# A change to a kernel

A Trainium2 kernel in Tile for eight cores. Each change is traced through the code before it is run; then its result is given, and at the end why.

## The inputs

From the reference program:

~~~python
D_MODEL = 2048
BATCH = 1
SEQ = 1024
DEPTH = 1
D_MIX = D_MODEL
D_BRANCH = D_MIX // 4
RWKV_HEAD = 64
RWKV_HEADS = D_BRANCH // RWKV_HEAD
RWKV_LORA_W = 64
RWKV_LORA_A = 64
RWKV_GN_EPS = 64e-5
ATT_HEAD = 64
ATT_Q_HEADS = D_BRANCH // ATT_HEAD
ATT_KV_HEADS = 2
ATT_GROUP = ATT_Q_HEADS // ATT_KV_HEADS
WINDOW = 128
ATT_BLOCK = WINDOW
NEG_INF = -1e30
POOL_WINDOWS = (2, 4, 8, 16)
POOL_GROUPS = len(POOL_WINDOWS)
POOL_CH = D_BRANCH // POOL_GROUPS
SGU_CHUNK = 128
SGU_GROUPS = 4
SGU_CH = D_BRANCH // SGU_GROUPS
LN_EPS = 1e-5
NORM_EPS = 1e-6
A_COLS = 3 * D_BRANCH + RWKV_LORA_W + RWKV_LORA_A
B_COLS = D_BRANCH + 2 * ATT_KV_HEADS * ATT_HEAD
C_COLS = D_BRANCH
D_COLS = 2 * D_BRANCH
G_COLS = D_MIX
D_IN = A_COLS + B_COLS + C_COLS + D_COLS + G_COLS
SPLITS = (A_COLS, A_COLS + B_COLS, A_COLS + B_COLS + C_COLS, A_COLS + B_COLS + C_COLS + D_COLS)
kernel_name = 'hybrid_parallel_rwkv7_swa_pool_sgu'
_first_inputs = setup_float32
~~~

The reference program's inputs, by name, type and shape, before any split over the cores:

~~~text
x: bfloat16 [1, 1024, 2048]
pre_norm_w: bfloat16 [1, 2048]
post_norm_w: bfloat16 [1, 2048]
w_in: bfloat16 [1, 2048, 6016]
shift_mu: bfloat16 [1, 1664]
rwkv_w0: bfloat16 [1, 512]
rwkv_w_up: bfloat16 [1, 64, 512]
rwkv_a0: bfloat16 [1, 512]
rwkv_a_up: bfloat16 [1, 64, 512]
rwkv_k_k: bfloat16 [1, 512]
rwkv_k_a: bfloat16 [1, 512]
rwkv_r_k: bfloat16 [1, 8, 64]
rwkv_ln_w: bfloat16 [1, 512]
rwkv_ln_b: bfloat16 [1, 512]
attn_sinks: bfloat16 [1, 8]
pool_w: bfloat16 [1, 4, 128, 128]
pool_scale: bfloat16 [1, 512]
sgu_norm_w: bfloat16 [1, 512]
sgu_w: bfloat16 [1, 4, 128, 128]
sgu_b: bfloat16 [1, 4, 128]
w_out: bfloat16 [1, 2048, 2048]
~~~

## The kernel

This version passes the check below. Parts that the changes do not touch are left out, as marked.

~~~python
import numpy as np
import ml_dtypes
import concourse.bass as bass
from concourse import mybir
BF = mybir.dt.bfloat16
F32 = mybir.dt.float32
I32 = mybir.dt.int32
OP = mybir.AluOpType
AF = mybir.ActivationFunctionType
AX = mybir.AxisListType
MUL, ADD, SUB, MAX = OP.mult, OP.add, OP.subtract, OP.max
GROUPS = [list(range(8))]
H = slice(64, 128)
LO = slice(0, 64)
T = 1024
ORDERED = {mybir.EngineType.PE, mybir.EngineType.Pool, mybir.EngineType.SP, mybir.EngineType.DVE, mybir.EngineType.Activation}
CW = float(np.exp(-0.5))
class Clock:
# ... lines 19 to 27 left out
    def where(ap):
        es = mybir.dt.size(ap.dtype) if hasattr(mybir.dt, "size") else (4 if ap.dtype in (F32, I32) else 2)
        dims = list(ap.ap)
        try:
            st, n = int(dims[0][0]), int(dims[0][1])
# ... lines 33 to 76 left out
    def run(self, gens):
        live = [[g, None] for g in gens]
        while live:
            now = self.t["T"]
            best, when = None, 1e7
            for th in live:
                r = th[1]() if th[1] else 0.0
                if r <= now + 0.02:
                    best, when = th, now
                    break
                if r < when:
                    best, when = th, r
            assert best is not None, "no stage can go on"
            self.t["T"] = max(now, when)
            try:
                best[1] = next(best[0])
            except StopIteration:
                live.remove(best)
# ... lines 95 to 144 left out
def kernel(tc, ins, outs):
    nc = tc.nc
    clk = Clock()
    V, S, P, PE = Eng(nc.vector, "V", clk), Eng(nc.scalar, "A", clk), Eng(nc.gpsimd, "P", clk), Eng(nc.tensor, "T", clk)
# ... lines 149 to 158 left out
    with tc.manual_schedule(engines=ORDERED), pool_ctx as pool, wk_ctx as wk, mm_ctx as pmm, pk_ctx as pwk, \
# ... lines 160 to 162 left out
        def wt(shape, dt, tag):
            return wk.tile(shape, dt, name=tag, tag=tag)
# ... lines 165 to 167 left out
        banks = [pmm.tile([128, 512], F32, name=f"mm{i}") for i in range(4)]
        def on(*aps):
            return lambda: max(clk.ready(a) for a in aps)
        def eng(keys, *aps, slack=0.8):
            return lambda: max([clk.t[k] - slack for k in keys] + [clk.ready(a) for a in aps])
        def flag(*names):
            return lambda: max(flags.get(n, 1e8) for n in names)
        def both(*cs):
            return lambda: max(c() for c in cs)
        def mark(name, dt=0.0):
            flags[name] = max(clk.t.values()) + dt if dt else 0.0
# ... lines 179 to 183 left out
        def give(i):
            free[i] = clk.touch.get(banks[i][:].tensor.name, 0.0) + clk.LAT
# ... lines 186 to 190 left out
        arena = tl([128, 16384], BF, "arena")
# ... lines 192 to 197 left out
        ident = cns[:, 0:128]
        prew_b = tl([128, 16], BF, "prew_b")
        magic = tl([128, 4], F32, "magic")
# ... lines 201 to 209 left out
        wc = arena[:, 14336:16384].rearrange("p (a n) -> p a n", a=16)
# ... lines 211 to 215 left out
        def hold(dst, src):
            V.tensor_copy(out=dst, in_=src)
# ... lines 218 to 252 left out
        sk_b = tl([128, 1], BF, "sk_b")
# ... lines 254 to 257 left out
        sink = tl([128, 1], F32, "sink")
        nsink = tl([128, 1], F32, "nsink")
# ... lines 260 to 270 left out
        def rsqrt(dst, v, n, tag):
            a = wt([128, n], F32, "rsq_a" + tag)
            V.tensor_scalar(out=a[:].bitcast(I32), in0=v.bitcast(I32), scalar1=1, scalar2=None,
                            op0=OP.arith_shift_right)
            V.tensor_tensor(out=dst.bitcast(I32), in0=magic[:, 0:n], in1=a[:].bitcast(I32), op=SUB)
            for _ in range(2):
                yield eng("V", dst)
                V.tensor_tensor(out=a[:], in0=dst, in1=dst, op=MUL)
                V.scalar_tensor_tensor(out=a[:], in0=a[:], scalar=-0.5, in1=v, op0=MUL, op1=MUL)
                V.scalar_tensor_tensor(out=dst, in0=a[:], scalar=1.5, in1=dst, op0=ADD, op1=MUL)
        def rsqrt1(dst, v):
            a = wt([128, 2], F32, "rsq_1")
            V.tensor_scalar(out=a[:, 0:1].bitcast(I32), in0=v.bitcast(I32), scalar1=1, scalar2=None, op0=OP.arith_shift_right)
            V.tensor_tensor(out=dst.bitcast(I32), in0=magic[:, 0:1], in1=a[:, 0:1].bitcast(I32), op=SUB)
            V.tensor_scalar(out=a[:, 1:2], in0=v, scalar1=-0.5, scalar2=None, op0=MUL)
            for _ in range(2):
                V.tensor_scalar(out=a[:, 0:1], in0=dst, scalar1=a[:, 1:2], scalar2=dst, op0=MUL, op1=MUL)
                V.tensor_scalar(out=dst, in0=a[:, 0:1], scalar1=1.5, scalar2=dst, op0=ADD, op1=MUL)
        hq = tl([128, 8, 4, 4, 128], BF, "hq")
        hT = [arena[:, 12288 + 512 * i:12800 + 512 * i].rearrange("p (a n) -> p a n", a=4) for i in range(4)]
# ... lines 291 to 298 left out
        P.memset(loT[:, 0:2], 0.0)
        P.memset(kAll[H], 0.0)
        ssq = tl([128, 2], F32, "ssq")
        junk = arena[:, 4096:5120]
        act(out=junk[:], in_=x_own[:, 0:1024], func=AF.Square, accum_out=ssq[:, 0:1])
        junk2 = arena[:, 5120:6144]
        V.scalar_tensor_tensor(out=junk2[:], in0=x_own[:, 1024:2048], scalar=1.0, in1=x_own[:, 1024:2048],
                               op0=MUL, op1=MUL, accum_out=ssq[:, 1:2])
        ms = tl([128, 1], F32, "ms")
        V.tensor_scalar(out=ms[:], in0=ssq[:, 0:1], scalar1=ssq[:, 1:2], scalar2=2048e-6, op0=ADD, op1=ADD)
        rx = tl([128, 1], F32, "rx")
        rsqrt1(rx[:], ms[:])
        xs = arena[:, 2048:4096]
# ... lines 312 to 314 left out
        V.tensor_scalar(out=prew[:], in0=prew_b[:], scalar1=float(np.sqrt(2048.0)), scalar2=None, op0=MUL)
        for i in range(4):
            pt = ps((128, 4, 128), BF)
            for a in range(4):
                PE.transpose(out=pt[:, a, :], in_=xs[:, (4 * i + a) * 128:(4 * i + a + 1) * 128], identity=ident)
            if i % 2 == 0:
                V.tensor_tensor(out=hT[i][:], in0=pt[:],
                                in1=prew[:, 4 * i:4 * i + 4].unsqueeze(2).to_broadcast([128, 4, 128]), op=MUL)
            else:
                for a in range(4):
                    act(out=hT[i][:, a, :], in_=pt[:, a, :], func=AF.Copy, scale=prew[:, 4 * i + a:4 * i + a + 1])
        junk_ps = ps()
        for _ in range(9):
            PE.matmul(junk_ps[:], lhsT=ident, rhs=xs[:, 0:512], start=True, stop=True)
        shared = [hq[:], loT[:], kAll[:], vAll[:]] + [t[:] for t in st_rx + ba_rx + cd_rx + os_rx]
        with tc.collective(replica_groups=GROUPS, shared_outs=shared, sems=18) as cc:
# ... lines 331 to 334 left out
            for i in range(4):
                inc = bcast(hq[:, :, i], hT[i][:], sem[i], repeat="R p a f -> S p R a f")
                cc.wait_inc(sem[i], inc, acquire=[hq[:, :, i]])
            hold(wlo[0:1, 0, 0:1], hT[2][0:1, 0, 0:1])
            SY.dma_start(out=wlo[:], in_=w_in[:, :, 1536:1664])
            param_math()
            def lora():
# ... lines 342 to 345 left out
                S.copy(out=lo_s[:], in_=plo[:])
                loV = loT[:, 2:2 + T].rearrange("p (r f) -> p r f", r=8)
                i1 = bcast(loV, lo_s[:], sem[4], repeat="R p f -> S p R f")
                cc.wait_inc(sem[4], i1, acquire=[loV])
                hold(wkv[0:1, 0, 0:1], lo_s[0:1, 0:1])
            AR = tl([128, 2, 4, 2, 128], BF, "AR")
            P.memset(AR[LO, 0], 0.0)
            P.memset(AR[H, 1], 0.0)
            rmask = tl([128, 512], F32, "rmask")
            P.memset(rmask[:], 1.0)
            P.memset(rmask[:].rearrange("p (c t) -> p c t", c=4)[:, :, 0:1], 0.0)
            mz = tl([128, 3, 514], BF, "mz")
            P.memset(mz[H, :, 0:2], 0.0)
            qz = [tl([128, 512], BF, f"qz{p}") for p in range(2)]
            P.memset(qz[0][H], 0.0)
            P.memset(qz[1][H], 0.0)
            TM = tl([128, 8 * 192 + 64], BF, "TM")
            P.memset(TM[:, 1536:1600], 0.0)
            MT = tl([128, 8 * 64 + 64], BF, "MT")
            P.memset(MT[:], 0.0)
            S_all = tl([128, 8, 64], BF, "S_all")
            P.memset(S_all[:], 0.0)
            QS = tl([128, 1024], BF, "QS")
            P.memset(QS[H], 0.0)
            vn = tl([128, 64 + 4 * 64], BF, "vn")
            P.memset(vn[:, 0:64], 0.0)
            ones_b = tl([64, 512], BF, "ones_b")
            P.memset(ones_b[:], 1.0)
            cs = tl([64, 16 + T], F32, "cs")
            P.memset(cs[:, 0:16], 0.0)
# ... lines 376 to 380 left out
            par_rows = {0: H, 1: LO}
            z1 = tl([128, 3, 512], BF, "z1")
            def evac_z(i, p, src, eng):
                rows = src[1]
                for dst, sc in ((z1[par_rows[p], i, :], hp[rows, 4 + i:5 + i]), (mz[par_rows[p], i, 1:513], par[rows, i:i + 1])):
                    if eng is S:
                        act(out=dst, in_=src[0], func=AF.Copy, scale=sc)
                    else:
                        V.tensor_scalar(out=dst, in0=src[0], scalar1=sc, scalar2=None, op0=MUL)
            a_rk, a_qv = banks[0:2], banks[2:4]
            def first(ws, q):
                for a_, w_, p_ in ws:
                    for k in range(4 * q, 4 * q + 4):
                        mmk(a_, w_, k, p_)
            f_rk = [(a_rk[p], wg["rk"], p) for p in range(2)]
            f_qv = [(a_qv[p], wg["qv"], p) for p in range(2)]
            def own_kv():
# ... lines 398 to 401 left out
                k_s = kvs[LO, 0:1024].rearrange("p (a n) -> p a n", a=8)
                for g in range(2):
                    S.copy(out=k_s[:, 4 * g:4 * g + 4, :], in_=pk_[64 * g:64 * g + 64, :].unsqueeze(1).to_broadcast([64, 4, 128]))
# ... lines 405 to 408 left out
                V.tensor_copy(out=v_s[:].rearrange("p (g s) f -> p g s f", g=2),
                              in_=pv_[:].rearrange("p (g f) -> p g f", g=2).unsqueeze(2).to_broadcast([128, 2, 4, 64]))
                kV = kAll[LO]
                vV = vAll[:].rearrange("p (r f) -> p r f", r=8)
                i2 = bcast(kV, k_s[:], sem[5], rearrange="R p S f -> S p R f")
                cc.wait_inc(sem[5], i2, acquire=[kV])
                i3 = bcast(vV, v_s[:], sem[6], rearrange="R p S f -> S p R f")
# ... lines 416 to 423 left out
            wload(wg["cd"][:, :, 0:64], 3968 + 1024, 64)
            wload(wg["cd"][:, :, 64:128], 3968 + 1536, 64)
            wcsel = bass.ds((pid // 2) * 128 + 2432, 128)
            SY.dma_start(out=wc[:], in_=w_in[:, :, wcsel])
# ... lines 428 to 431 left out
            wload(wg["cu"][:, :, 64:128], 2944, 64)
            SY.dma_start(out=sk_b[:], in_=ins["attn_sinks"][0, bass.ds(pid, 1)].partition_broadcast(128))
# ... lines 434 to 442 left out
            SY.dma_start(out=sgb[H], in_=ins["sgu_b"][0, 0].partition_broadcast(64))
# ... lines 444 to 446 left out
            def composite():
                V.scalar_tensor_tensor(out=plw[:], in0=plw[:], scalar=0.5, in1=psb[:], op0=MUL, op1=MUL)
                wcT = wt([128, 16, 128], BF, "big4")
                for i in range(2):
                    bk = yield from take()
                    pt = bfv(bk).rearrange("p (a n) -> p a n", a=8)
# ... lines 453 to 459 stand in the diff
                    give(bk)
                for i in range(2):
                    bk = yield from take()
                    yield on(wcT[:, 8 * i:8 * i + 8, :])
                    pt = banks[bk][:].rearrange("p (a n) -> p a n", a=8)
                    for a in range(8):
                        PE.matmul(pt[:, a, :], lhsT=wcT[:, 8 * i + a, :], rhs=plw[:], start=True, stop=True)
                    yield eng("A", pt)
                    S.copy(out=wg["cu"][:, 8 * i:8 * i + 8, 0:64], in_=pt[:])
                    give(bk)
            def out_params():
                V.tensor_copy(out=rk2[LO, 1:2], in_=rk2[H, 0:1])
                V.tensor_scalar(out=par[:, 8:10], in0=par_c[:], scalar1=0.5, scalar2=None, op0=MUL)
                V.tensor_scalar(out=lnw_b[:], in0=lnw_b[:], scalar1=0.5, scalar2=None, op0=MUL)
            def sgu_setup():
                V.tensor_scalar(out=sgb[H], in0=sgb[H], scalar1=0.5, scalar2=None, op0=MUL)
                swT = tl([128, 128], BF, "swT")
                bk = yield from take()
                pt = bfv(bk)[:, 0:128]
                PE.transpose(out=pt, in_=swr[:], identity=ident)
                yield eng("V", pt)
                V.tensor_tensor(out=swT[:], in0=pt, in1=cns[:, 8 * 128:9 * 128], op=MUL)
                give(bk)
                return swT
            def lora_shift():
                tlo = arena[:, 0:1024]
                d1 = arena[:, 1024:2048]
                V.tensor_scalar(out=tlo[:], in0=loT[:, 2:2 + T], scalar1=hp[:, 7:8], scalar2=None, op0=MUL)
                V.tensor_scalar(out=d1[:], in0=loT[:, 1:1 + T], scalar1=par[:, 3:4], scalar2=None, op0=MUL)
                V.tensor_tensor(out=tlo[:], in0=tlo[:], in1=d1[:], op=ADD)
                act(out=tlo[LO], in_=tlo[LO], func=AF.Tanh)
# ... lines 491 to 494 left out
            sg = {}
            def gate(name, p):
                bk = yield from take()
                a = banks[bk]
# ... lines 499 to 505 stand in the diff
                s = tl([128, 512], BF, f"sg{name}{p}")
                V.scalar_tensor_tensor(out=s[:], in0=th[:], scalar=1.0, in1=a[:], op0=ADD, op1=MUL)
                give(bk)
                sg[name, p] = s
                mark(("sg", name, p))
# ... lines 511 to 514 left out
            def rwkv_pre(tlo):
# ... lines 516 to 518 left out
                tw = arena[:, 5632:6656].bitcast(F32)
                act(out=tw[:], in_=px[:], func=AF.Tanh, scale=0.5, bias=hp[:, 0:1])
# ... lines 521 to 524 left out
                act(out=ta[:], in_=px[:], func=AF.Tanh, scale=0.5, bias=hp[:, 1:2])
                V.tensor_scalar(out=tw[:], in0=tw[:], scalar1=-0.5 * CW, scalar2=-0.5 * CW, op0=MUL, op1=ADD)
                L = arena[:, 3584:4608].bitcast(F32)
                V.tensor_tensor_scan(out=L[:], data0=rmask[:], data1=tw[:], initial=0.0, op0=MUL, op1=ADD)
                Lc = arena[:, 4608:5632].bitcast(F32)
                V.tensor_tensor(out=c4(Lc[:]), in0=c4(L[:]), in1=c4(L[:])[:, :, 63:64].to_broadcast([128, 4, 128]), op=SUB)
                V.tensor_tensor(out=tw[:], in0=Lc[:], in1=tw[:], op=SUB)
                return ta, tw, L, Lc
            def rwkv_exp(ta, tw, L, Lc):
                E, Ei, Em = [arena[:, 2048 + 512 * n:2560 + 512 * n] for n in range(3)]
                act(out=Em[:], in_=tw[:], func=AF.Exp)
                act(out=Ei[:], in_=Lc[:], func=AF.Exp, scale=-1.0)
                act(out=E[:], in_=Lc[:], func=AF.Exp)
                D1 = wt([64, 8], F32, "D1")
                F = wt([64, 8], F32, "F")
                for p in range(2):
                    act(out=D1[:, 4 * p:4 * p + 4], in_=c4(L[par_rows[p]])[:, :, 63], func=AF.Exp)
                    act(out=F[:, 4 * p:4 * p + 4], in_=c4(Lc[par_rows[p]])[:, :, 127], func=AF.Exp)
                return ta, E, Ei, Em, F, D1
            zrows = ((0, a_rk, LO), (1, a_rk, H), (2, a_qv, H))
            def rwkv_z(w_):
                i, a_, rows = zrows[w_]
                for p in range(2):
                    evac_z(i, p, (a_[p][rows], rows), V if i == 1 else S)
            def rwkv_zadd(i):
                V.tensor_copy(out=mz[LO, i, 0:1], in_=mz[H, i, 512:513])
                V.tensor_tensor(out=z1[:, i, :], in0=z1[:, i, :], in1=mz[:, i, 0:512], op=ADD)
            def ev_q():
                for p in range(2):
                    S.copy(out=qz[p][LO], in_=a_qv[p][LO])
            def rwkv(pre):
                ta, E, Ei, Em, F, D1 = pre
                rr, kk = z1[:, 0, :], z1[:, 1, :]
                k0 = arena[:, 6656:7168]
                V.tensor_scalar(out=k0[:], in0=kk, scalar1=par[:, 6:7], scalar2=None, op0=MUL)
                SQ = wt([128, 512], BF, "SQ")
                act(out=SQ[:], in_=kk, func=AF.Square, scale=par[:, 6:7])
                ga = arena[:, 7168:7680]
                V.tensor_scalar(out=ga[:], in0=ta[:], scalar1=0.5, scalar2=0.5, op0=MUL, op1=ADD)
                kf = arena[:, 7680:8192]
                V.tensor_scalar(out=kf[:], in0=ta[:], scalar1=hp[:, 2:3], scalar2=hp[:, 3:4], op0=MUL, op1=ADD)
# ... lines 566 to 575 left out
                P.tensor_tensor(out=RK[:], in0=rr, in1=kf[:], op=MUL)
# ... lines 577 to 584 left out
                V.tensor_scalar(out=rss[:], in0=pss[:, 0].rearrange("q p c -> q (p c)"), scalar1=1e-24, scalar2=None, op0=MAX)
# ... lines 586 to 591 left out
                V.tensor_tensor(out=F[:, 0:7], in0=F[:, 0:7], in1=D1[:, 1:8], op=MUL)
                NT = wt([128, 8, 128], BF, "NT")
                AM = wt([128, 8, 384], BF, "AM")
                rk.update(Bt=Bt, Kt=Kt, AM=AM, bon=bon)
                for c in range(8):
                    pa = ps()
                    cc_ = slice(128 * (c % 4), 128 * (c % 4) + 128)
                    ar = AR[:, c // 4, c % 4].rearrange("p a t -> p (a t)")
                    PE.matmul(pa[:, 0:256], lhsT=Bt[:, cc_], rhs=ar, start=True, stop=True)
                    PE.matmul(pa[:, 256:512], lhsT=Kt[:, cc_], rhs=ar, start=True, stop=True)
# ... lines 602 to 607 stand in the diff
                def prep(l):
                    if l > 6:
                        return
                    if l:
                        Yf[l] = wk.tile([128, 8, 128], BF, name="Yf", tag="Yf", bufs=3)
                        P.memset(Yf[l][:].rearrange("p c t -> p (c t)").rearrange("p (n h b) -> p n h b", h=2, b=1 << l)[:, :, 1, :], 0.0)
                    NL[l] = wk.tile([128, 8, 128], BF, name="NL", tag="NL", bufs=3)
                    (V if l < 2 else P).tensor_tensor(out=NL[l][:], in0=NT[:], in1=mask(l), op=MUL)
                for l in range(2):
# ... lines 617 to 623 stand in the diff
                    py = ps((128, 4, 128))
                    for c in range(4):
                        PE.matmul(py[:, c, :], lhsT=NL[0][:, 4 * p + c, :], rhs=ident, start=True, stop=False)
                        PE.matmul(py[:, c, :], lhsT=ident, rhs=ident, start=False, stop=True)
                    if p:
                        V.tensor_copy(out=X[:, 4 * p:4 * p + 4, :], in_=py[:])
                    else:
                        S.copy(out=X[:, 4 * p:4 * p + 4, :], in_=py[:])
                prep(2)
                for l in range(1, 7):
# ... lines 634 to 643 left out
                    for p in range(2):
                        yield on(X[:, 4 * p:4 * p + 4, :], NL[l][:])
                        for c in range(4):
                            PE.matmul(pcols(py[p], 0, c), lhsT=NL[l][:, 4 * p + c, :], rhs=cols(X[:, 4 * p + c, :], 0), start=True, stop=True)
                        if p:
                            V.tensor_copy(out=cols4(Yf[l], p, 0), in_=half_bank(py[p], 0))
                        else:
                            S.copy(out=cols4(Yf[l], p, 0), in_=half_bank(py[p], 0))
                    prep(l + 2)
                    for p in range(2):
                        yield on(Yf[l][:, 4 * p:4 * p + 4, :], XT[:, 4 * p:4 * p + 4, :])
                        if l < 6:
                            for c in range(4):
                                g = 4 * p + c
                                PE.matmul(pcols(py[p], 256, c), lhsT=ident, rhs=cols(X[:, g, :], 0), start=True, stop=False)
                                PE.matmul(pcols(py[p], 256, c), lhsT=XT[:, g, :], rhs=cols(Yf[l][:, g, :], 0), start=False, stop=True)
                            if p:
                                V.tensor_copy(out=cols4(X, p, 0), in_=half_bank(py[p], 256))
                            else:
                                S.copy(out=cols4(X, p, 0), in_=half_bank(py[p], 256))
                        pxt = ps()
                        for c in range(4):
                            g = 4 * p + c
                            if p:
                                PE.matmul(pcols(pxt, 0, c), lhsT=ident, rhs=cols(XT[:, g, :], 1), start=True, stop=False)
                            PE.matmul(pcols(pxt, 0, c), lhsT=Yf[l][:, g, :], rhs=cols(XT[:, g, :], 1), start=not p, stop=True)
                        if p:
                            S.copy(out=cols4(XT, p, 1), in_=half_bank(pxt, 0))
# ... lines 672 to 678 stand in the diff
                    q = slice(4 * p, 4 * p + 4)
                    pw = ps((128, 4, 128))
                    yield on(XT[:, q, :], WR[:, q, :])
                    for c in range(4):
                        PE.matmul(pw[:, c, :], lhsT=XT[:, 4 * p + c, :], rhs=WR[:, 4 * p + c, :], start=True, stop=True)
                    V.tensor_tensor(out=W[:, q, :], in0=pw[:], in1=rss[:, q].unsqueeze(2).to_broadcast([128, 4, 128]), op=MUL)
                for p in range(2):
                    q = slice(4 * p, 4 * p + 4)
                    yield on(W[:, q, :])
                    pmg = ps((128, 4, 128))
                    for c in range(4):
                        g = 4 * p + c
                        o = g * 192
                        PE.matmul(pmg[:, c, 0:64], lhsT=W[:, g, :], rhs=tmx[:, g, 0:64], start=True, stop=True)
                        PE.matmul(pmg[:, c, 64:128], lhsT=TM[:, o:o + 128], rhs=W[:, g, 64:128], start=True, stop=False)
# ... lines 694 to 700 stand in the diff
                    V.tensor_tensor(out=c4(QS[LO, 512 * p:512 * p + 512]), in0=c4(pq[LO]), in1=AR[par_rows[p], p, :, 1, :], op=ADD)
                rk["W"] = W
# ... lines 703 to 716 stand in the diff
                TMv = TM[:, 0:1536].rearrange("q (p c n) -> q p c n", p=2, c=4)
                tmx = rk["tmx"] = TM[:, 0:1536].rearrange("q (c n) -> q c n", c=8)
                half = {0: slice(64, 128), 1: slice(0, 64)}
                b3 = yield from take()
                pt3 = bfv(b3)[:, 0:512].rearrange("p (c t) -> p c t", c=4)
                for c in range(4):
                    PE.transpose(out=pt3[:, c, :], in_=vv[:, 128 * c:128 * c + 128], identity=ident)
                yield eng("A", pt3)
                for p in range(2):
                    S.copy(out=TMv[:, p, :, 128:192], in_=pt3[:, :, half[p]])
                give(b3)
                b4 = yield from take()
                yield on(TMv[:, :, :, 128:192])
                pav = banks[b4][:].rearrange("p (c n) -> p c n", c=8)
                for c in range(8):
                    PE.matmul(pav[:, c, :], lhsT=AM[:, c, 128:256], rhs=tmx[:, c, 128:192], start=True, stop=True)
                yield eng("A", pav)
                S.copy(out=WR[:, :, 64:128], in_=pav[:])
                give(b4)
                b1 = yield from take()
                pt1 = bfv(b1).rearrange("p (i c t) -> p i c t", i=2, c=4)
                for i, t_ in enumerate((Bt, Kt)):
                    for c in range(4):
                        PE.transpose(out=pt1[:, i, c, :], in_=t_[:, 128 * c:128 * c + 128], identity=ident)
                    yield None
                for p in range(2):
                    yield eng("A", pt1)
                    for i in range(2):
                        S.copy(out=TMv[:, p, :, 64 * i:64 * i + 64], in_=pt1[:, i, :, half[p]])
                give(b1)
                b2 = yield from take()
                pt2 = bfv(b2).rearrange("p (c t) -> p c t", c=8)
                for c in range(8):
                    PE.transpose(out=pt2[:, c, :], in_=AR[:, c // 4, c % 4, 0, :], identity=ident)
                for p in range(2):
                    yield eng("A", pt2)
                    act(out=WR[:, 4 * p:4 * p + 4, 0:64], in_=pt2[:, 4 * p:4 * p + 4, half[p]], func=AF.Copy, scale=-1.0)
                give(b2)
                mark("tok")
                bonv = rk["bonv"] = wt([128, 8, 64], BF, "bonv")
                P.tensor_tensor(out=bonv[:], in0=tmx[:, :, 128:192], in1=bon[:].unsqueeze(2).to_broadcast([128, 8, 64]), op=MUL)
            def rwkv_out(p):
                yield flag("tok", ("S", p))
                W, AM, tmx, bonv = rk["W"], rk["AM"], rk["tmx"], rk["bonv"]
                yield on(S_all[:, 4 * p + 3, :])
                pyy = ps((128, 4, 64))
                for c in range(4):
                    g = 4 * p + c
                    PE.matmul(pyy[:, c, :], lhsT=AM[:, g, 0:128], rhs=W[:, g, 64:128], start=True, stop=False)
                    PE.matmul(pyy[:, c, :], lhsT=AM[:, g, 256:384], rhs=tmx[:, g, 128:192], start=False, stop=False)
                    PE.matmul(pyy[:, c, :], lhsT=QS[:, 128 * g:128 * g + 128], rhs=S_all[:, g, :], start=False, stop=True)
                yv = wt([128, 4, 64], F32, f"yv{p}")
                S.copy(out=yv[:], in_=pyy[:])
                ysq = wt([128, 4, 64], F32, f"ysq{p}")
                act(out=ysq[:], in_=pyy[:], func=AF.Square)
                st = wt([128, 3, 4], F32, f"gst{p}")
                yield eng("V", yv[:])
                V.tensor_reduce(out=st[:, 0, :], in_=yv[:], axis=AX.X, op=ADD)
                V.tensor_scalar(out=st[:, 0, :], in0=st[:, 0, :], scalar1=1.0 / 64, scalar2=None, op0=MUL)
                yield eng("V", ysq[:])
                V.tensor_reduce(out=st[:, 1, :], in_=ysq[:], axis=AX.X, op=ADD)
                V.tensor_tensor(out=st[:, 2, :], in0=st[:, 0, :], in1=st[:, 0, :], op=MUL)
                yield eng("V")
                V.scalar_tensor_tensor(out=st[:, 1, :], in0=st[:, 1, :], scalar=1.0 / 64, in1=st[:, 2, :], op0=MUL, op1=SUB)
                V.tensor_scalar(out=st[:, 1, :], in0=st[:, 1, :], scalar1=0.0, scalar2=64e-5, op0=MAX, op1=ADD)
                rs = wt([128, 4], F32, f"grs{p}")
                yield from rsqrt(rs[:], st[:, 1, :], 4, str(p))
                V.scalar_tensor_tensor(out=st[:, 0, :], in0=st[:, 0, :], scalar=-1.0, in1=rs[:], op0=MUL, op1=MUL)
                yield eng("A", st[:])
                ynt = wt([128, 4, 64], BF, f"ynt{p}")
                for c in range(4):
                    if c % 2:
                        V.tensor_scalar(out=ynt[:, c, :], in0=yv[:, c, :], scalar1=rs[:, c:c + 1], scalar2=st[:, 0, c:c + 1], op0=MUL, op1=ADD)
                    else:
                        act(out=ynt[:, c, :], in_=yv[:, c, :], func=AF.Identity, scale=rs[:, c:c + 1], bias=st[:, 0, c:c + 1])
                yield eng("V", ynt[:])
                V.tensor_tensor(out=ynt[:], in0=ynt[:], in1=lnw_b[:].unsqueeze(1).to_broadcast([128, 4, 64]), op=MUL)
                V.tensor_tensor(out=yab[p][:, :, 64:128], in0=ynt[:], in1=bonv[:, 4 * p:4 * p + 4, :], op=ADD)
                yield flag(("att", p), ("sg", "ba", p))
                yield on(yab[p][:])
                pyt = ps((128, 512), BF)[:]
                for c in range(4):
                    PE.transpose(out=pyt[:, 128 * c:128 * c + 128], in_=yab[p][:, c, :], identity=ident)
                V.scalar_tensor_tensor(out=ba_src[p][:, :, 0, :], in0=c4(pyt), scalar=par[:, 8:9], in1=c4(sg["ba", p][:]), op0=ADD, op1=MUL)
                dup(ba_src[p])
                a2a("ba", p, 11 + p)
                mark(("barx", p), 2.5)
                yield flag(("barx", p), ("po2", p))
# ... lines 805 to 811 stand in the diff
                    bk = yield from take()
                    bks.append(bk)
                    pp = banks[bk][:].rearrange("p (j n) -> p j n", j=2)
                    bb = btab[:, 0:2, :] if (p == 0 and i == 0) else btab[:, 1:3, :]
                    for j in range(2):
                        b = 4 * p + 2 * i + j
                        q = qz[p][:, 128 * (2 * i + j):128 * (2 * i + j) + 128]
                        PE.matmul(pp[:, j, :], lhsT=ident, rhs=bb[:, j, :], start=True, stop=False)
                        if b == 0:
                            PE.matmul(pp[:, j, 0:128], lhsT=q, rhs=kAll[:, 0, :], start=False, stop=False)
                            PE.matmul(pp[:, j, 128:256], lhsT=q, rhs=kAll[:, 0, :], start=False, stop=True)
                        else:
                            PE.matmul(pp[:, j, :].rearrange("p (a t) -> p a t", a=2), lhsT=q, rhs=kAll[:, b - 1:b + 1, :], start=False, stop=True)
                    yield eng("V", pp)
                    V.tensor_reduce(out=m[:, 2 * i:2 * i + 2], in_=pp[:], axis=AX.X, op=MAX)
                nm = wt([128, 4], F32, "att_nm")
                V.tensor_scalar(out=nm[:], in0=m[:], scalar1=-0.125, scalar2=nsink[:], op0=MUL, op1=OP.min)
                sm = wt([128, 4], F32, "att_sm")
                pe_ = wt([128, 4, 256], BF, "att_p")
                for b in range(4):
                    yield eng("A", nm[:])
                    act(out=pe_[:, b, :], in_=banks[bks[b // 2]][:, 256 * (b % 2):256 * (b % 2) + 256], func=AF.Exp, scale=0.125, bias=nm[:, b:b + 1], accum_out=sm[:, b:b + 1])
                    if b % 2:
# ... lines 835 to 840 stand in the diff
                for b in range(4):
                    for j in range(2):
                        PE.transpose(out=ptp[:, 2 * b + j, :], in_=pe_[:, b, 128 * j:128 * j + 128], identity=ident)
                pT = wt([128, 8, 128], BF, "att_pT")
                for h in range(2):
                    yield eng("A", ptp)
                    S.copy(out=pT[:, 4 * h:4 * h + 4, :], in_=ptp[:, 4 * h:4 * h + 4, :])
                give(bk)
                yield eng("V", es[:])
                V.tensor_tensor(out=sm[:], in0=sm[:], in1=es[:], op=ADD)
                V.reciprocal(out=sm[:], in_=sm[:])
                V.tensor_scalar(out=sm[:], in0=sm[:], scalar1=0.5, scalar2=None, op0=MUL)
                bk = yield from take()
                po = banks[bk][:, 0:256].rearrange("p (b n) -> p b n", b=4)
                yield on(pT[:])
# ... lines 856 to 864 left out
                V.tensor_tensor(out=yab[p][:, :, 0:64], in0=po[:], in1=sm[:].unsqueeze(2).to_broadcast([128, 4, 64]), op=MUL)
                give(bk)
                mark(("att", p))
            def dv_proj():
                for g in range(8):
# ... lines 870 to 905 stand in the diff
                for k in range(16):
                    mmk(a, wg["cu"], k, p)
# ... lines 908 to 916 stand in the diff
                yield eng("V")
                d = wt([64, 512], F32, "pd")
                lag = cs[:, bass.ds((16 + 512 * p) - (2 << (pidV // 2)), 512)]
                V.tensor_tensor(out=d[:], in0=cs[:, cur], in1=lag, op=SUB)
                if p == 0:
                    V.tensor_tensor(out=d[:, 0:16], in0=d[:, 0:16], in1=ctab[LO, 1:17], op=MUL)
                yield eng("V")
                yc = mz[LO, p, 0:512]
                V.scalar_tensor_tensor(out=yc[:], in0=d[:], scalar=ctab[LO, 0:1], in1=a[LO], op0=MUL, op1=SUB)
                give(bk)
# ... lines 927 to 939 stand in the diff
                for p in range(2):
                    yield flag(("cdrx", p), ("att", 0), ("att", 1), ("sg", "ba", p))
                    yield from outp("cd", p, True, False)
                    mark(("po2", p))
            def stage_gate():
                for n_, p in (("cd", 0), ("cd", 1), ("ba", 0), ("ba", 1)):
                    yield from gate(n_, p)
            def stage_attn():
                yield from attn(0)
                yield from attn(1)
            def dfin(p, gv, gu, yc, swT):
                yield eng("V")
# ... lines 952 to 970 stand in the diff
                for b in range(4):
                    PE.matmul(pd[:, 128 * b:128 * b + 128], lhsT=vn[:, 64 * b:64 * b + 128], rhs=swT[:], start=True, stop=True)
                yield eng("V", pd[:])
                yd = wt([128, 512], BF, "jk")
                V.scalar_tensor_tensor(out=c4(yd[H]), in0=c4(pd[H]), scalar=par[H, 9:10],
                                       in1=sgb[H].unsqueeze(1).to_broadcast([64, 4, 128]), op0=MUL, op1=ADD)
                give(bk)
                V.tensor_tensor(out=cd_src[p][H, :, 0, :], in0=c4(yd[H]), in1=c4(gu[H]), op=MUL)
                dup(cd_src[p])
            def a2a(nm, p, s):
                src = (ba_src if nm == "ba" else cd_src)[p]
                dst = (ba_rx if nm == "ba" else cd_rx)[p]
                inc = bcast(dst[:], src[:].rearrange("p j d t -> p (j d) t"), sem[s], rearrange="R p S f -> S p R f")
                cc.wait_inc(sem[s], inc, acquire=[dst[:]])
            po2 = {}
            def outp(nm, p, first, last):
                rx_ = (ba_rx if nm == "ba" else cd_rx)[p]
                if first:
                    po2[p] = []
                    for h in range(2):
                        po2[p].append(banks[(yield from take())])
# ... lines 992 to 996 left out
            def fin(p):
                os_ = wt([128, 2], F32, "os")
                zp = wg["cd" if p else "qv"][:].rearrange("p a n -> p (a n)")[:, 1024:2048]
                yield on(po2[p][0][:], po2[p][1][:])
# ... lines 1001 to 1004 left out
                inc = bcast(os_rx[p][:], os_[:], sem[13 + p], repeat="R p f -> S p R f")
                cc.wait_inc(sem[13 + p], inc, acquire=[os_rx[p][:]])
                t = wt([128, 8, 2], F32, "ost")
                V.tensor_tensor(out=t[:], in0=os_rx[p][:], in1=ctab[:, 17:25].unsqueeze(2).to_broadcast([128, 8, 2]), op=MUL)
                v = wt([128, 1], F32, "osv")
                V.tensor_reduce(out=v[:], in_=t[:].rearrange("p r k -> p (r k)"), axis=AX.X, op=ADD)
                V.tensor_scalar(out=v[:], in0=v[:], scalar1=1.0 / 2048, scalar2=1e-6, op0=MUL, op1=ADD)
# ... lines 1012 to 1014 left out
                V.scalar_tensor_tensor(out=o[:], in0=zp[:], scalar=r[:], in1=xres[p][:], op0=MUL, op1=ADD)
                inc = bcast(o_rx[p][:], o[:], sem[15 + p], repeat="R p f -> S p R f")
# ... lines 1017 to 1019 left out
            wo = {}
            def wo_load(nm, lo, hi):
                wo[nm] = arena[:, (0 if nm == "ba" else 8192):(8192 if nm == "ba" else 16384)].rearrange("p (r n) -> p r n", r=8)
                for hs, base in ((LO, lo), (H, hi)):
                    SY.dma_start(out=wo[nm][hs], in_=ins["w_out"][0, base:base + 512, :].rearrange("(r p) n -> p r n", p=64))
# ... lines 1025 to 1031 stand in the diff
                for p in range(2):
                    t = wg["rk"][:].rearrange("p a n -> p (a n)")[:, 1024 * p:1024 * p + 1024]
                    SY.dma_start(out=t[:], in_=ins["x"][0, bass.ds((pid // 2) * 128 + 512 * p, 128),
                                                       bass.ds((pid % 2) * 1024, 1024)])
                    xres.append(t)
                wo_load("ba", 512, 0)
# ... lines 1038 to 1051 left out
            rw = rwkv(pre)
            next(rw)
            own_kv()
            dv_proj()
            gvb = wt([128, 8, 64], F32, "gvb")
# ... lines 1057 to 1060 stand in the diff
~~~

## The check

Each version is built for the chip and then run in the instruction-level simulator with its race detector on. The run must end, and the outputs must be finite and agree with the reference within bounds. A version can fail by a data race, a semaphore race, a deadlock, NaN or inf, wrong values, a read of memory that it has not written, or a refusal by the build. The simulator fills memory that was never written with NaN and refuses most reads of bytes that still belong to an earlier tile. Tile gives a tile its slot at its first write; tiles of one tag take their slots in the order in which the code first writes them, while other ready work may be reordered; a deadlock over slots is found when the kernel is built.

## Change 1, to the kernel above

~~~diff
--- before.py
+++ after.py
@@ -453,7 +453,7 @@
                     for a in range(8):
                         PE.transpose(out=pt[:, a, :], in_=wc[:, 8 * i + a, :], identity=ident)
                     if i:
-                        mark("wc")
+                        wo_load("cd", 1024, 1536)
                     for a in range(0, 8, 4):
                         yield eng("A", pt)
                         S.copy(out=wcT[:, 8 * i + a:8 * i + a + 4, :], in_=pt[:, a:a + 4, :])
@@ -499,7 +499,7 @@
                 for k in range(16):
                     mmk(a, wg[name], k, p)
                     yield None
-                yield both(flag("gelu"), eng("A", a[:]))
+                yield eng("A", a[:])
                 th = rmask[:].bitcast(BF)[:, 512 * p:512 * p + 512]
                 act(out=th[:], in_=a[:], func=AF.Tanh, scale=0.5)
                 yield eng("V", th)
@@ -602,6 +602,8 @@
                     act(out=NT[:, c, :], in_=pa[:, 0:128], func=AF.Copy, scale=rss[:, c:c + 1])
                     V.tensor_tensor(out=AM[:, c, :], in0=pa[:, 128:512], in1=cns[:, 1024:1408], op=MUL)
                     yield eng("V", slack=0.8)
+                    if c == 5:
+                        mark("scores")
                 def mask(l):
                     return cns[:, 128 * (l + 1):128 * (l + 2)].unsqueeze(1).to_broadcast([128, 8, 128])
                 Yf, NL = {}, {}
@@ -617,7 +619,7 @@
                     prep(l)
                 X = wt([128, 8, 128], BF, "X")
                 XT = wt([128, 8, 128], BF, "XT")
-                mark("scores")
+                mark("AM")
                 V.tensor_tensor(out=XT[:], in0=NL[0][:], in1=ident.unsqueeze(1).to_broadcast([128, 8, 128]), op=ADD)
                 yield on(NL[0][:])
                 for p in range(2):
@@ -672,7 +674,8 @@
                         else:
                             V.tensor_tensor(out=cols4(XT, p, 1), in0=half_bank(pxt, 0), in1=cols4(XT, p, 1), op=ADD)
                 W = wt([128, 8, 128], BF, "W")
-                GF = wt([64, 8, 64], F32, "GF")
+                GF = wt([128, 8, 64], BF, "GF")
+                P.memset(GF[H], 0.0)
                 yield flag("tok")
                 WR, tmx = rk["WR"], rk["tmx"]
                 for p in range(2):
@@ -694,7 +697,7 @@
                         PE.matmul(pmg[:, c, 64:128], lhsT=TM[:, o + 64:o + 192], rhs=tmx[:, g, 128:192], start=False, stop=True)
                     V.tensor_tensor(out=MT[LO, 256 * p:256 * p + 256].rearrange("p (c n) -> p c n", c=4), in0=pmg[LO, :, 0:64],
                                     in1=ident[LO, 0:64].unsqueeze(1).to_broadcast([64, 4, 64]), op=ADD)
-                    V.tensor_tensor(out=GF[:, q, :], in0=pmg[LO, :, 64:128], in1=F[:, q].unsqueeze(2).to_broadcast([64, 4, 64]), op=MUL)
+                    S.copy(out=GF[LO, q, :], in_=pmg[LO, :, 64:128])
                     pq = ps()
                     for c in range(4):
                         PE.matmul(pq[:, 128 * c:128 * c + 128], lhsT=W[:, 4 * p + c, :], rhs=AM[:, 4 * p + c, 0:128], start=True, stop=True)
@@ -703,14 +706,15 @@
                 for c in range(7):
                     yield on(S_all[:, c, :], MT[LO, 256 * (c // 4):256 * (c // 4) + 256])
                     pst = ps((128, 64))
-                    PE.matmul(pst[:], lhsT=MT[:, 64 * c:64 * c + 128], rhs=S_all[:, c, :], start=True, stop=True)
-                    V.scalar_tensor_tensor(out=S_all[LO, c + 1, :], in0=pst[LO], scalar=F[:, c:c + 1], in1=GF[:, c, :], op0=MUL, op1=ADD)
+                    PE.matmul(pst[:], lhsT=ident, rhs=GF[:, c, :], start=True, stop=False)
+                    PE.matmul(pst[:], lhsT=MT[:, 64 * c:64 * c + 128], rhs=S_all[:, c, :], start=False, stop=True)
+                    act(out=S_all[LO, c + 1, :], in_=pst[LO], func=AF.Copy, scale=F[:, c:c + 1])
                     if c == 2:
                         mark(("S", 0))
                 mark(("S", 1))
             rk = {}
             def tokmajor():
-                yield flag("scores", "z2")
+                yield flag("AM", "z2")
                 Bt, Kt, AM, bon = rk["Bt"], rk["Kt"], rk["AM"], rk["bon"]
                 vv = z1[:, 2, :]
                 WR = rk["WR"] = wt([128, 8, 128], BF, "WR")
@@ -805,7 +809,7 @@
                 yield from outp("ba", p, False, True)
                 yield from fin(p)
             def attn(p):
-                yield both(flag("gelu", "sink"), lambda: 5.8)
+                yield lambda: 5.8
                 m = wt([128, 4], F32, "att_m")
                 bks = []
                 for i in range(2):
@@ -835,6 +839,7 @@
                         give(bks[b // 2])
                 es = wt([128, 4], F32, "att_es")
                 act(out=es[:], in_=nm[:], func=AF.Exp, bias=sink[:])
+                mark(("exp", p))
                 bk = yield from take()
                 ptp = bfv(bk).rearrange("p (b t) -> p b t", b=8)
                 yield on(pe_[:])
@@ -870,36 +875,42 @@
                     for k in range(16):
                         PE.matmul(banks[0][:, 64 * g:64 * g + 64], lhsT=hq[:, g, k // 4, k % 4, :], rhs=wdv[:, k, :], start=k == 0, stop=k == 15)
             def stage_ev():
+                yield flag("scores")
+                yield eng("A")
+                ev_q()
                 for i, p in ((2, 0), (2, 1)):
                     yield eng("A")
                     evac_z(i, p, (a_qv[p][H], H), S)
-                yield eng("A")
-                ev_q()
-                give(2)
-                give(3)
+                    give(2 + p)
                 yield eng("V")
                 rwkv_zadd(2)
                 mark("z2")
                 yield eng("A")
-                act(out=gvb[:], in_=banks[0][:].rearrange("p (g n) -> p g n", g=8), func=AF.Gelu)
+                S.copy(out=gvb[:], in_=banks[0][:].rearrange("p (g n) -> p g n", g=8))
                 give(0)
+            def stage_st():
+                yield flag(("exp", 0), ("exp", 1))
+                yield eng("A")
+                act(out=gvb[:], in_=gvb[:], func=AF.Gelu)
                 q = wdv[:].rearrange("p a n -> p (a n)").bitcast(F32).rearrange("p (g n) -> p g n", g=8)
                 P.tensor_tensor(out=q[:], in0=gvb[:], in1=gvb[:], op=MUL)
                 for p in range(2):
                     st = tl([128, 8], F32, f"dst{p}")
+                    yield eng("V", gvb[:])
+                    V.tensor_reduce(out=st[:, 0:4], in_=gvs[p], axis=AX.X, op=ADD)
                     yield eng("V", q)
-                    V.tensor_reduce(out=st[:, 0:4], in_=gvs[p], axis=AX.X, op=ADD)
-                    yield eng("V")
                     V.tensor_reduce(out=st[:, 4:8], in_=q[:, 4 * p:4 * p + 4], axis=AX.X, op=ADD)
                     inc = bcast(st_rx[p][:], st[:], sem[7 + p], repeat="R p f -> S p R f")
                     cc.wait_inc(sem[7 + p], inc, acquire=[st_rx[p][:]])
                     mark(("st", p), 3.0)
-                yield flag("wc")
-                hold(arena[0:1, 8192:8193], st[0:1, 0:1])
+                hold(arena[0:1, 0:1], st[0:1, 0:1])
                 late_loads()
-                V.tensor_copy(out=sink[:], in_=sk_b[:])
-                V.tensor_scalar(out=nsink[:], in0=sk_b[:], scalar1=-1.0, scalar2=None, op0=MUL)
-                mark("sink")
+            def stage_gu(res):
+                yield flag(("exp", 0), ("exp", 1), ("cu", 0), ("cu", 1))
+                for p in range(2):
+                    yield eng("A")
+                    act(out=res[p][0][H], in_=res[p][0][H], func=AF.Gelu)
+                mark("gu")
             def cu(p):
                 bk = yield from take()
                 a = banks[bk]
@@ -908,9 +919,7 @@
                     yield None
                 gu = wt([128, 512], BF, f"gu{p}")
                 yield eng("A", a[:])
-                act(out=gu[H], in_=a[H], func=AF.Gelu)
-                if p:
-                    mark("gelu")
+                S.copy(out=gu[H], in_=a[H])
                 cur = slice(16 + 512 * p, 16 + 512 * p + 512)
                 yield eng("V")
                 V.tensor_tensor_scan(out=cs[:, cur], data0=ones_b[:], data1=a[LO], initial=cs[:, 15 + 512 * p:16 + 512 * p], op0=MUL, op1=ADD)
@@ -927,13 +936,16 @@
                 return gu, yc
             def stage_cd():
                 yield from composite()
-                res = []
+                V.tensor_copy(out=sink[:], in_=sk_b[:])
+                V.tensor_scalar(out=nsink[:], in0=sk_b[:], scalar1=-1.0, scalar2=None, op0=MUL)
+                res = cures
                 for p in range(2):
                     res.append((yield from cu(p)))
+                    mark(("cu", p))
                 swT = yield from sgu_setup()
                 for p in range(2):
                     gu, yc = res[p]
-                    yield flag(("sg", "cd", p), ("st", p))
+                    yield flag(("sg", "cd", p), ("st", p), "gu")
                     yield from dfin(p, gvs[p], gu, yc, swT)
                     a2a("cd", p, 9 + p)
                     mark(("cdrx", p), 3.0)
@@ -952,19 +964,26 @@
                 V.tensor_tensor(out=cd_src[p][LO, :, 0, :], in0=c4(yc[:]), in1=c4(sg["cd", p][LO]), op=MUL)
                 V.tensor_tensor(out=gu[H], in0=gu[H], in1=sg["cd", p][H], op=MUL)
                 yield eng("V")
-                st = wt([128, 8], F32, "dsum")
+                st = wt([128, 8], F32, f"dsum{p}")
                 V.tensor_reduce(out=st[:], in_=st_rx[p][:].rearrange("p r k -> p k r"), axis=AX.X, op=ADD)
-                V.tensor_scalar(out=st[:], in0=st[:], scalar1=1.0 / 512, scalar2=None, op0=MUL)
-                mq = wt([128, 4], F32, "dmq")
-                V.tensor_tensor(out=mq[:], in0=st[:, 0:4], in1=st[:, 0:4], op=MUL)
-                V.tensor_tensor(out=mq[:], in0=st[:, 4:8], in1=mq[:], op=SUB)
-                V.tensor_scalar(out=mq[:], in0=mq[:], scalar1=0.0, scalar2=1e-5, op0=MAX, op1=ADD)
-                rs = wt([128, 4], F32, "drs")
-                yield eng("V")
-                yield from rsqrt(rs[:], mq[:], 4, "d")
-                yield eng("V")
+                P.tensor_scalar(out=st[:], in0=st[:], scalar1=1.0 / 512, scalar2=None, op0=MUL)
+                mq = wt([128, 4], F32, f"dmq{p}")
+                P.tensor_tensor(out=mq[:], in0=st[:, 0:4], in1=st[:, 0:4], op=MUL)
+                P.tensor_tensor(out=mq[:], in0=st[:, 4:8], in1=mq[:], op=SUB)
+                P.tensor_scalar(out=mq[:], in0=mq[:], scalar1=0.0, scalar2=1e-5, op0=MAX, op1=ADD)
+                rs = wt([128, 4], F32, f"drs{p}")
+                a_ = wt([128, 8], F32, f"rsq_d{p}")
+                yield on(mq[:])
+                V.tensor_scalar(out=a_[:, 0:4].bitcast(I32), in0=mq[:].bitcast(I32), scalar1=1, scalar2=None, op0=OP.arith_shift_right)
+                V.tensor_tensor(out=rs[:].bitcast(I32), in0=magic[:], in1=a_[:, 0:4].bitcast(I32), op=SUB)
+                P.tensor_scalar(out=a_[:, 4:8], in0=mq[:], scalar1=-0.5, scalar2=None, op0=MUL)
+                for _ in range(2):
+                    P.tensor_tensor(out=a_[:, 0:4], in0=rs[:], in1=rs[:], op=MUL)
+                    P.tensor_tensor(out=a_[:, 0:4], in0=a_[:, 0:4], in1=a_[:, 4:8], op=MUL)
+                    P.tensor_scalar(out=a_[:, 0:4], in0=a_[:, 0:4], scalar1=1.5, scalar2=None, op0=ADD)
+                    P.tensor_tensor(out=rs[:], in0=rs[:], in1=a_[:, 0:4], op=MUL)
                 for b in range(4):
-                    V.tensor_scalar(out=vn[:, 64 + 64 * b:128 + 64 * b], in0=gv[:, b, :], scalar1=st[:, b:b + 1], scalar2=rs[:, b:b + 1], op0=SUB, op1=MUL)
+                    P.tensor_scalar(out=vn[:, 64 + 64 * b:128 + 64 * b], in0=gv[:, b, :], scalar1=st[:, b:b + 1], scalar2=rs[:, b:b + 1], op0=SUB, op1=MUL)
                 bk = yield from take()
                 yield on(vn[:])
                 pd = banks[bk]
@@ -1025,7 +1044,6 @@
             postw, xres = None, None
             def late_loads():
                 nonlocal postw, xres
-                wo_load("cd", 1024, 1536)
                 postw = wg["qv"][:].rearrange("p a n -> p (a n)")[:, 0:1024]
                 SY.dma_start(out=postw[:], in_=ins["post_norm_w"][0].partition_broadcast(128))
                 xres = []
@@ -1057,4 +1075,5 @@
             gvs = [gvb[:, 4 * p:4 * p + 4, :] for p in range(2)]
             clk.reset(T=0.0, V=1.9, A=0.0, P=0.5)
             free.update({1: 0.0})
-            clk.run([rw, rwkv_out(0), rwkv_out(1), stage_ev(), tokmajor(), stage_cd(), stage_attn(), stage_gate()])
+            cures = []
+            clk.run([rw, rwkv_out(0), rwkv_out(1), stage_ev(), tokmajor(), stage_attn(), stage_st(), stage_gu(cures), stage_cd(), stage_gate()])
~~~

### Trace

Step 1, the diff in order.
- `composite`: `mark("wc")` becomes `wo_load("cd", 1024, 1536)`, writing arena columns 8192:16384.
- `gate`: loses its wait on "gelu".
- `rwkv` chunk loop: marks "scores" at c == 5; the old mark is now "AM".
- `GF`: becomes [128, 8, 64] BF, upper half zeroed; the copy leaves out F; the state step adds an ident matmul and moves to ACT.
- `tokmajor`: waits "AM".
- `attn`: drops "gelu" and "sink"; marks ("exp", p).
- `stage_ev`: waits "scores", evacuates banks 2, 3, 0; gvb is copied raw.
- `stage_st`, `stage_gu`: new; they run the Gelus. `cu` copies raw.
- `stage_cd`: writes sink and nsink; waits "gu".
- `dfin`: moves the statistics to Pool under tags per p.
- `late_loads`: loses the cd load. The `clk.run` list is reordered.

Step 2, the cd load. With i = 1 the transposes of `wc[:, 8 * i + a, :]` for a = 0..7 are traced before `wo_load`, so all 16 wc blocks have been read in trace order when columns 14336:16384 are overwritten. hT, at 12288:14336, feeds the earlier projections. Tile orders the DMA after those reads. The printed scratch slices (tlo, E, L, tw, k0, kf) lie below 8192. Could `q` in `stage_st`, a view of wdv, lie in the overwritten range and be written later? The allocation of wdv is left out, so this stays open.

Step 3, flags. "wc", "gelu" and "sink" lose both their marks and their printed waits. "scores" is marked by rw on trip c = 5, so trips 0..5 have issued; `stage_ev` waits for it. "AM" is marked after the eight trips, and "z2" by `stage_ev`, so `tokmajor` can go on, and then "tok" is marked for rw. ("exp", p) comes from `attn`, which waits for no Gelu. ("cu", p) comes after `res.append`, so `stage_gu` finds res[0] and res[1]. "gu" depends on exp and cu only. No cycle appears in the printed waits.

Step 4, banks. At the start only bank 1 is free. `composite` takes one bank at a time and gives it back. `stage_ev` needs none and returns 2, 3, then 0. `attn` holds two for its scores and needs only the second, which `stage_ev` or `composite` supplies. `outp` for cd takes two per p only after both attentions, and its second pair waits on ("sg", "ba", 1), the last gate. No new hold-and-wait appears. `give(2 + p)` follows both reads of bank 2 + p, ev_q and evac_z.

Step 5, the state recurrence. Old: F·(MT'S) + F·pmg. New: pst = ident·GF + MT'S, then ACT scales by F, which is the same sum. At c = 0, S_all is zero, so pst[LO] = GF[LO, 0]; at c = 3 the MT slice is 192:320; at c = 6 it is 384:512, and S_all[LO, 7] is written. All 128 partitions of GF are read: LO is written by `S.copy(out=GF[LO, q, :], ...)` for q = 0:4 and 4:8, H by `P.memset(GF[H], 0.0)`. The two matmuls carry start True/False and then False/True, and as the Trainium skill states under PSUM, the first clears the bits and the second accumulates. Both operands are BF. The bf16 rounding of GF is of the kind S_all already takes. V and S both read pmg's bank, and Tile serialises engines within one bank.

Step 6, `attn` reads `qz[p][LO]`. The flag that placed it after `ev_q` is gone; `yield lambda: 5.8` and `take` remain. With a free bank 1 at T = 5.8 and "scores" not yet marked, the matmul would read unwritten qz. V begins at 1.9; one chunk costs V (120 + 384)/0.96 = 525 ns, six about 3.2 µs, with slack 0.8. The work left in rw before the chunks adds perhaps 1 µs, giving about 5.3. The margin is thin, but until "scores" the sole bank is also contended by `composite`, which asks for it from T = 0. So the order looks right, though no flag enforces it.

Step 7, nsink. `attn` reads it in `V.tensor_scalar(out=nm[:], ..., scalar2=nsink[:])` after two takes and two reduces. It is written in `stage_cd` after four bank rounds of `composite`, again with no flag. Rounds 1 and 2 each have two ACT copies of 512, (172 + 512)/1.2 = 570 ns each, so about 2 µs with transposes; rounds 3 and 4 have one copy each. Uncontended, that ends near 6.6. Attention starts at 5.8 and needs a bank, four or five matmuls and a 512-column PSUM reduce, twice, with V shared with rw's last chunks: 8 or later. Against this, `stage_ev` stands ahead of `stage_cd` in the list and puts about 3 µs of copies on ACT near T = 5.3, delaying rounds 3 and 4. Those same copies hold back banks 2 and 3, so the second attention bank is delayed too. The order is probable, not proven. A loss would be a read of unwritten memory. `sink` itself is read later, in the es activation.

Step 8, Pool in `dfin`. st, mq, rs, a_ and gv are SBUF; GpSimd may not touch PSUM, and none of these is there. P reads gvb after its Gelu, as ("st", p) follows it. The integer shift and subtraction stay on V. a_[:, 4:8] = -0.5·v; each round gives rs·(1.5 - 0.5·v·rs²), the same iteration. Consecutive Pool instructions read the same partitions they wrote, so the Trainium skill's GPSIMD warning about another core's partitions does not apply. The vn slices 64..320 are covered by b = 0..3; columns 0:64 were zeroed.

Step 9, Gelu timing. gvb is copied from bank 0 in `stage_ev`, and `stage_st` changes it in place after both exps. Could `stage_st` run before that copy? exp needs attention, which runs beyond the copy's likely slot, and V and ACT order in `stage_ev` precede it. gu[H] is Gelued in place before `dfin` multiplies it by sg.

Step 10, late loads. `hold(arena[0:1, 0:1], st...)` and `wo_load("ba")` come directly after the second st mark with no yield between. ba outputs need po2, which needs st for both p, so wo["ba"] and xres exist by then. Space: GF falls from 2048 to 1024 bytes per partition, and the new small tags add about a hundred bytes.

Step 11, weighing. The recurrence, Pool arithmetic, flags and banks close. Open are the placement of wdv and two accesses ordered only by the clock model. The riskiest is the read of `nsink[:]`; nothing but the bank and ACT order puts `V.tensor_scalar(out=nsink[:], ...)` first, though the estimate favours it. Should it fail, an unwritten read is likeliest, then wrong values through wo["cd"]. A pass is the forecast, with reserve.

Verdict before the run: it passes the check (chance of passing: 62 in 100).

### Result

The version read memory that it had not written, or went out of bounds.

~~~text
concourse.bass_interp.WorkerFailure: Worker process crashed during simulation: 1 (exit code 1), 4 (exit code 1), 7 (exit code 1)
Worker 1 raised RuntimeError: Attempt to read data for sbuf tensor nsink_165 (id: 29) accessed memory that's uninitialized
(The other workers' errors are in this exception's `raised`, and on stderr.)
~~~

## Trying a fix

Step 7 found this fault: `nsink`, named by worker 1 as `nsink_165`, is read in `attn` with only the clock model placing its write in `stage_cd` first. A repair can supply the lost "sink" flag. Steps 6 and 9 name the same slip for `qz` and `gvb`.

~~~diff
--- before.py
+++ after.py
@@ -810,5 +810,5 @@
                 yield from fin(p)
             def attn(p):
-                yield lambda: 5.8
+                yield both(flag("qz", "sink"), lambda: 5.8)
                 m = wt([128, 4], F32, "att_m")
                 bks = []
@@ -879,4 +879,5 @@
                 yield eng("A")
                 ev_q()
+                mark("qz")
                 for i, p in ((2, 0), (2, 1)):
                     yield eng("A")
@@ -889,6 +890,7 @@
                 S.copy(out=gvb[:], in_=banks[0][:].rearrange("p (g n) -> p g n", g=8))
                 give(0)
+                mark("gv")
             def stage_st():
-                yield flag(("exp", 0), ("exp", 1))
+                yield flag(("exp", 0), ("exp", 1), "gv")
                 yield eng("A")
                 act(out=gvb[:], in_=gvb[:], func=AF.Gelu)
@@ -939,4 +941,5 @@
                 V.tensor_copy(out=sink[:], in_=sk_b[:])
                 V.tensor_scalar(out=nsink[:], in0=sk_b[:], scalar1=-1.0, scalar2=None, op0=MUL)
+                mark("sink")
                 res = cures
                 for p in range(2):
~~~

The flags put the writes of `sink`, `nsink`, `qz` and the raw `gvb` before their readers in trace order. `composite` and `stage_ev` wait for nothing from attention, and `attn` waits before it takes a bank, so no cycle forms. No space is added. The risk left is a hidden second fault: the early cd load could overlap `wdv`, whose place is left out, and the later attention shifts the order of the other stages. Chance of passing: 77 in 100.

The patched version passed the check.

The run confirms that the patched version passes the check; it was not run on a chip. The patch cures the fault. It holds all of `attn`, the score matmuls included, until `composite` is done, so it gives up that overlap, though only `nm` and `es` need "sink". The "qz" and "gv" flags were not tested alone and are not proven needed. The forecast's overlap with `wdv` was a guess at left-out lines.

## Why change 1 failed

Tile derives dependencies from traced accesses, so the write must be traced before the read. Before the change, `mark("sink")` and `flag("gelu", "sink")` at the head of `attn` ensured it. The result would be unreliable on a chip as well: the program reads whatever those bytes held as the clamp and the bias of the exponentials (not run).

The trace in hindsight. Step 7 went wrong. It found the exact pair and wrote "again with no flag", then closed it with "The order is probable, not proven", from an estimate of about 6.6 against "8 or later". The estimate itself noted that `stage_ev` delays `composite`'s later rounds on ACT, and still favoured the write. `clk.run` takes the first ready stage in list order, and `stage_attn()` precedes `stage_cd()`; the step applied list order to `stage_ev` but not to `stage_attn()`. Step 3 had listed "sink" as losing its mark and wait without asking what they protected.

Step 6's read of `qz` and step 9's in-place Gelu of `gvb` likewise rested on the clock; the patched version gives each a flag. Step 11 named the right access and the right failure kind but forecast a pass.

To carry over. When a change takes away the flag between a write and a read in interleaved stages, or moves either of them, show that the write is still traced before the first read: by a flag, by program order within one stage, or by an exact replay of the clock model. A rough time estimate does not show it.
